# A change to a kernel

A Trainium2 kernel in raw Bass. Each change is traced through the code before it is run; then its result is given, and at the end why.

## The inputs

From the reference program:

~~~python
D_MODEL = 1024
BATCH = 1
SEQ = 512
DEPTH = 2
LRU_WIDTH = D_MODEL
LRU_BLOCKS = 8
LRU_BLOCK_W = LRU_WIDTH // LRU_BLOCKS
CONV_W = 4
LRU_C = 8.0
MLA_HEADS = 8
QK_NOPE = 128
QK_ROPE = 64
QK_HEAD = QK_NOPE + QK_ROPE
V_HEAD = D_MODEL // MLA_HEADS
Q_RANK = 256
KV_RANK = 128
ROPE_THETA = 10000.0
Q_BLOCK = 128
D_FF = -(-8 * D_MODEL // (3 * 256)) * 256
EPS = 1e-6
D_IN = LRU_WIDTH + Q_RANK + KV_RANK + QK_ROPE + 2 * D_MODEL
IN_SPLIT_POINTS = (LRU_WIDTH,
                   LRU_WIDTH + Q_RANK,
                   LRU_WIDTH + Q_RANK + KV_RANK,
                   LRU_WIDTH + Q_RANK + KV_RANK + QK_ROPE,
                   LRU_WIDTH + Q_RANK + KV_RANK + QK_ROPE + D_MODEL)
DEPTH_2 = 1
D_MIX = D_MODEL
MLSTM_WIDTH = D_MIX // 2
MLSTM_HEADS = 4
MLSTM_HEAD_DIM = MLSTM_WIDTH // MLSTM_HEADS
MLSTM_CHUNK = 64
CONV_WIDTH = 4
POOL_WIDTH = D_MIX - MLSTM_WIDTH
POOL_WINDOWS = (2, 4, 8, 16)
POOL_GROUPS = len(POOL_WINDOWS)
N_EXPERTS = 32
TOP_K = 4
def setup_inputs(seed=0):
    out = dict(first_inputs(seed))
    for name, value in second_inputs(seed + 1).items():
        if name != "x":
            out[name + "_2"] = value
    return out
def setup_inputs(seed=0):
    import zlib
    import numpy as np
    out = dict(_drawn_inputs(seed))
    spreads = {}
    factors = {'lru_ba': 8.0,
     'lru_bx': 4.388,
     'q_norm_g': 8.0,
     'kv_norm_g': 5.631,
     'ig_b_2': 64.0,
     'b_gate_2': 8.0,
     'b_up_2': 24.771,
     'b_down_2': 8.0,
     'head_norm_g_2': 2.855}
    for name, (base, spread) in spreads.items():
        noise = np.random.default_rng([zlib.crc32(name.encode()), seed]).standard_normal(out[name].shape)
        drawn = base * np.exp(spread * noise) if base else spread * noise
        out[name] = __import__('jax').numpy.asarray(drawn.astype(out[name].dtype))
    for name, factor in factors.items():
        out[name] = (out[name] * factor).astype(out[name].dtype)
    return out
~~~

## The kernel

This version passes the check below. Parts that the changes do not touch are left out, as marked.

~~~python
from contextlib import ExitStack
import numpy as np
import concourse.bass as bass
from concourse import mybir
F32 = mybir.dt.float32
F32R = mybir.dt.float32r
BF16 = mybir.dt.bfloat16
I32 = mybir.dt.int32
U32 = mybir.dt.uint32
ACT = mybir.ActivationFunctionType
ALU = mybir.AluOpType
AX = mybir.AxisListType
P = 128
D = 1024
S = 512
KD = D // P
NT = S // P
DEPTH = 2
HEADS = 8
NOPE, ROPE = 128, 64
QR, KVR = 256, 128
DFF = 2816
NF = DFF // P // 2
C_Q = D
C_KV = D + QR
C_KR = C_KV + KVR
C_GA = C_KR + ROPE
C_GB = C_GA + D
# ... lines 29 to 35 stand in the diff
K_MASK, K_TRI, K_LT = 390, 518, 646
K_INV, K_I32, K_I48 = 774, 790, 822
K_I64 = 892
NK = 1020
RAW_SLOTS, W_SLOTS = 4, 3
ADA_CHUNKS = 6 * D // 256
SLOT = 2048
class Signals:
    def __init__(self, nc, ctx, names, at, tag=""):
        self.sem = {n: ctx.enter_context(nc.semaphore(n + tag)) for n in names.split()}
        self.count = {n: 0 for n in self.sem}
        self.at, self.known = at, dict(at)
    def inc(self, name, number=None, also=(), n=1):
        self.count[name] += n
        for key in [(name, number), *also]:
            self.at[key] = (name, self.count[name])
        return self.sem[name], n
    def event(self, name, number=None):
        sem, value = self.known[name, number] if self.known else (next(iter(self.sem)), 1)
        return self.sem[sem], value
    def last(self, name):
        return self.sem[name], self.count[name]
# ... lines 58 to 66 left out
    for half in range(2):
# ... lines 68 to 80 left out
        self.sg, self.l, self.chunks, self.prev, self.used, self.hi = sg, l, chunks, prev, used, hi
# ... lines 82 to 129 left out
def column_sums(pe, out, sq, one, first, last):
    for t in range(NT):
        ins = pe.matmul(out[:, t:t + 1], sq[:, t * P:(t + 1) * P], one[:, 0:1], start=first and t == 0, stop=last, skip_group_check=True)
    return ins
def spread(pe, out, cols, ident):
    for t in range(NT):
        ins = pe.matmul(out[:, t * P:(t + 1) * P], cols[:, t:t + 1].broadcast_to([P, P]), ident, start=True, stop=True)
    return ins
def log1p(v, sg, sem, out, u, s, p):
    v.tensor_scalar(s, u, 2.0, None, ALU.add).then_inc(*sg.inc(sem))
    v.wait_ge(*sg.last(sem))
    v.reciprocal(s, s).then_inc(*sg.inc(sem))
# ... lines 142 to 151 left out
        v.tensor_scalar(out, out, 1.0 / n, None, ALU.add).then_inc(*sg.inc(sem))
        v.wait_ge(*sg.last(sem))
    v.scalar_tensor_tensor(out, out, 2.0, s, ALU.mult, ALU.mult).then_inc(*sg.inc(sem))
# ... lines 155 to 161 stand in the diff
        sp.wait_ge(*L.prev.sg.event("vec_used"))
    sp.dma_start(m["vec"][:], W["vecs"][l]).then_inc(*sg.inc("vec_in", n=16))
# ... lines 164 to 169 left out
    for n, (kind, i, _) in enumerate(L.chunks):
# ... lines 171 to 173 left out
        if n == 4:
            if L.prev:
                sp.wait_ge(*L.prev.sg.event("acc", FIRST_GROUP["fo", 2 * KD - 1]))
# ... lines 177 to 194 left out
        elif kind == "uq":
            parts = []
            for k in range(2):
                dst = raw[:, k * 1024:(k + 1) * 1024].rearrange("p (h n) -> p h n", h=4)
                src = w_uq[:, k, 4 * i:4 * i + 4, :]
# ... lines 200 to 209 left out
        else:
            half, j = divmod(i, KD)
            parts = [(raw[:, 0:NF * P].rearrange("p (k n) -> p k n", k=NF),
                      w_fo[:, half * NF:(half + 1) * NF, j * P:(j + 1) * P])]
        for dst, src in parts:
            sp.dma_start(dst, src).then_inc(*sg.inc(f"raw_in{slot}", also=[("raw", n)], n=16))
# ... lines 216 to 220 left out
SCALE = (NOPE + ROPE) ** -0.5
def layer_act(act, L, after, start, m, b):
    K, X, HH, sg = m["K"], m["X"], m["HH"], L.sg
    fed = [AHEAD if L.prev else 0]
# ... lines 225 to 227 left out
            fed[0] += 1
    def square(t, k):
# ... lines 230 to 235 stand in the diff
        elif L.prev:
            act.wait_ge(*L.prev.sg.event("stat", 2))
        else:
            act.wait_ge(*start.event("st_stat", KD - 1))
        out, sums = (m["rc"], b[4][:, 0:NT]) if t or L.prev else (m["rstd"], b[4][:])
        act.activation(out[:], sums, ACT.Sqrt, bias=K[:, eps:eps + 1], scale=1.0 / D).then_inc(*sg.inc("act_root", t))
        scale, shift = (8, 0) if t == 0 else (32, 24)
        act.wait_ge(*sg.event("ada_out", t))
        for k in range(KD):
            if t == 0 and not L.prev and k in (0, 4):
                feed(k // 4)
            act.wait_ge(*sg.event("dve_h", ("n", t, k)))
            if k >= 2:
                act.wait_ge(*sg.event("hl", (t, k - 2)))
            h = dict(scale=m["mod"][:, scale + k:scale + k + 1], bias=m["mod"][:, shift + k:shift + k + 1])
            act.activation(m["nh"][:, k % 2, :], m["nt"][:, k % 2, :], ACT.Identity, **h)
            act.activation(HH[:, k, :], m["nt"][:, k % 2, :], ACT.Identity, **h).then_inc(*sg.inc("act_hi", ("h", t, k)))
    norm(0, K_E6)
    act.wait_ge(*sg.event("absa"))
    act.activation(m["sm"][:, 8:16], m["sm"][:, 0:8], ACT.Exp, scale=-1.0).then_inc(*sg.inc("act_out", "expa"))
# ... lines 256 to 333 left out
    for h in range(-2, HEADS):
        if 0 <= h + 1 < HEADS:
            for q in Q_ORDER:
# ... lines 337 to 340 left out
                act.activation(m["P2"][:, (h + 1) % 2, P_AT[q]:P_AT[q] + w], score_bank(b, q), ACT.Exp,
                                       bias=m["nm"][:, n % 8:n % 8 + 1], scale=SCALE,
# ... lines 343 to 370 left out
    for q in range(2 * NF):
        half, j = divmod(q, NF)
# ... lines 373 to 392 left out
def layer_dve(v, L, after, start, m, b):
    f = lambda t: t.bitcast(F32)
    K, X, HH, HL, vec, mod, sg = m["K"], m["X"], m["HH"], m["HL"], m["vec"], m["mod"], L.sg
# ... lines 396 to 429 left out
    def norm(t):
        v.wait_ge(*sg.event("act_root", t))
        if t or L.prev:
            root = b[4]
            v.reciprocal(m["rc"][:], m["rc"][:]).then_inc(*sg.inc("dve_out", ("rc", t), also=[("rc", t)]))
            v.wait_ge(*sg.event("spread", t))
        else:
            root = m["rstd"]
# ... lines 438 to 448 left out
                v.tensor_tensor(HL[:, k - 1, :], m["nh"][:, (k - 1) % 2, :], f(HH)[:, k - 1, :],
                                ALU.subtract).then_inc(*sg.inc("dve_lo", ("h", t, k - 1), also=[("hl", (t, k - 1))]))
# ... lines 451 to 458 left out
    sm, hb = m["sm"], m["hb"]
# ... lines 460 to 553 left out
    for h in range(-2, HEADS):
        if 0 <= h + 1 < HEADS:
            for q in Q_ORDER:
                n = 4 * (h + 1) + q
                one = lambda t: m[t][:, n % 8:n % 8 + 1]
# ... lines 559 to 561 left out
                v.tensor_reduce(one("mx"), score_bank(b, q), AX.X, ALU.max).then_inc(*sg.inc("step_dve"))
                v.wait_ge(*sg.last("step_dve"))
                v.tensor_scalar(one("nm"), one("mx"), -SCALE, None, ALU.mult).then_inc(*sg.inc("dve_max", n, also=[("max", n)] + [("max", n - 2)] * (q == 2)))
        if h + 2 < HEADS:
# ... lines 566 to 569 left out
            v.tensor_tensor(m["qa"][:, a % 2, :], b[4][:], m["T"][:], ALU.mult).then_inc(*sg.inc("dve_qa", a, also=[("qa", a)]))
        if 0 <= h + 1 < HEADS:
            for q in Q_ORDER:
                n, w = 4 * (h + 1) + q, (q + 1) * P
                one = lambda t: m[t][:, n % 8:n % 8 + 1]
                v.wait_ge(*sg.event("act_exp", n))
                v.reciprocal(one("rec"), one("sum")).then_inc(*sg.inc("step_dve"))
                v.wait_ge(*sg.last("step_dve"))
                pp = m["P2"][:, (h + 1) % 2, P_AT[q]:P_AT[q] + w]
                v.tensor_scalar(pp, pp, one("rec"), None, ALU.mult).then_inc(*sg.inc("dve_p", n, also=[("p", n)]))
        if h >= 0:
            for kb in (2, 3):
# ... lines 582 to 585 left out
                v.tensor_copy(m["PT"][:, T_AT[kb]:T_AT[kb] + w], b[5 + kb % 2][:, 0:w]).then_inc(*sg.inc("dve_pt", (h, kb), also=[("pt", (h, kb))]))
# ... lines 587 to 589 left out
                feed(W_INDEX["out", h - 6])
            v.wait_ge(*sg.event("o", h))
            v.scalar_tensor_tensor(m["to"][:], m["tgb"][:, h, :], 1.0, b[7][:], ALU.add, ALU.mult).then_inc(*sg.inc("step_dve"))
# ... lines 593 to 598 stand in the diff
            k = (i * count + j) % KD
            v.wait_ge(*sg.event("acc", g + j))
            v.scalar_tensor_tensor(X[:, k, :], b[(g + j) % 4][:], mod[:, gain + k:gain + k + 1], X[:, k, :],
                                           ALU.mult, ALU.add).then_inc(*sg.inc("dve_free", g + j, also=[("free", g + j), *also]))
# ... lines 603 to 608 stand in the diff
    norm(1)
    for q in range(2 * NF):
        half, j = divmod(q, NF)
# ... lines 612 to 623 left out
        v.tensor_tensor(m["hidl"][:, j, :], fh, f(m["hidh"])[:, j, :], ALU.subtract).then_inc(*sg.inc("dve_lo", ("ff", q), also=[("ffl", q)]))
        if j == NF - 1:
            if half == 0 and not L.prev:
                v.wait_ge(*sg.event("ada_col", 15))
                modulate(b[7], 40, 48, ("vec_used", None))
            for jj in range(KD):
                feed(W_INDEX["fo", half * KD + jj] + 2)
                if half:
                    v.wait_ge(*sg.event("dve_free", FIRST_GROUP["fo", jj]))
                if half and jj == KD - 1:
# ... lines 634 to 639 stand in the diff
    one = K[:, K_ONE:K_ONE + P]
    def bank(g):
        if g >= 4:
            pe.wait_ge(*sg.event("free", g - 4))
        elif L.prev:
            pe.wait_ge(*L.prev.sg.event("free", GROUPS + g - 4))
        return b[g % 4]
# ... lines 647 to 657 stand in the diff
    def ada_columns(kind, i):
        r = L.ada_after.get((kind, i))
        if r is None:
# ... lines 661 to 665 left out
        for j in range(2):
            c = 2 * chunk + j
            ins = pe.matmul(b[7 if which == "own" else 6][:, c:c + 1], m["acc"][:, r % 2, j * P:(j + 1) * P], one[:, 0:1], start=True, stop=True)
        ins.then_inc(*sg.inc("pe_step", also=[("ada_col", r)]))
    def dense(kind, i, xh=HH, xl=HL, norm=None):
        n, g = W_INDEX[kind, i], FIRST_GROUP[kind, i]
        hi, lo = weights(n)
        for j in range(2):
            out = bank(g + j)
            for k in range(KD):
                c = k * 256 + j * P
                if norm is not None and j == 0:
                    pe.wait_ge(*sg.event("hl", (norm, k)))
                ins = split3(pe, out[:], hi[:, c:c + P], lo[:, c:c + P], xh[:, k, :], xl[:, k, :], k == 0, k == KD - 1)
            ins.then_inc(*sg.inc("pe_step", also=[("acc", g + j), *([("w_used", n)] if j else [])]))
# ... lines 681 to 716 left out
        ins = split3(pe, out[:], m["ckvh"][:, tok], m["ckvl"][:, tok], ukv_hi[:, c:c + 512], ukv_lo[:, c:c + 512], True, True)
# ... lines 718 to 723 left out
    for h in range(-2, HEADS):
# ... lines 725 to 737 left out
        if h + 2 < HEADS:
# ... lines 739 to 751 left out
            ins.then_inc(*sg.inc("pe_step", also=[("qr_acc", a)]))
# ... lines 753 to 755 left out
            ins.then_inc(*sg.inc("pe_step", also=[("kn_acc", a), *([("w_used", W_INDEX["uq", 0])] if a == 3 else []), *([("w_used", W_INDEX["uq", 1]), ("w_used", W_INDEX["ukv", 0])] if a == 7 else [])]))
        if h >= 0:
            for kb in range(4):
# ... lines 759 to 763 left out
                for q in range(kb, 4):
                    pe.wait_ge(*sg.event("p", 4 * h + q))
                    c = P_AT[q] + kb * P
                    ins = pe.transpose(b[5 + kb % 2][:, (q - kb) * P:(q - kb + 1) * P], m["P2"][:, h % 2, c:c + P], K[:, K_ID:K_ID + P])
                ins.then_inc(*sg.inc("pe_step", also=[("t", (h, kb))]))
# ... lines 769 to 774 left out
                                start=(kb == 0), stop=(kb == 3))
            ins.then_inc(*sg.inc("pe_step", also=[("o", h)]))
# ... lines 777 to 785 stand in the diff
            dense("fi", half * NF + j, norm=None if half or j else 1)
        for j in range(KD):
            i = half * KD + j
# ... lines 789 to 791 left out
            pe.wait_ge(*sg.event("ffl", half * NF + NF - 1))
            for k in range(NF):
                c = k * P
# ... lines 795 to 803 stand in the diff
    K = m["K"]
    if who == "sp":
        engine.dma_start(K[:], W["consts"][:, 0:K_KEPT]).then_inc(*sg.inc("st_k", n=16))
        engine.dma_start(m["mask0"][:], W["consts"][:, K_MASK:K_MASK + P]).then_inc(*sg.inc("st_k", n=16))
# ... lines 808 to 814 left out
    if who == "dve":
# ... lines 816 to 819 left out
        v.tensor_copy(m["idb"][:], K[:, K_ID:K_ID + P])
# ... lines 821 to 841 left out
        for t in range(0, 8):
            engine.wait_ge(*sg.event("st_xt", t))
            dst = m["X"][:, t, :]
# ... lines 845 to 897 left out
def tensors(nc, ctx):
    m = {}
    def at(name, kib, shape, dtype=F32):
        m[name] = nc.alloc_sbuf_tensor_at(name, [shape[0], *shape[1:]], dtype, offset=BASE + int(kib * KB))
# ... lines 902 to 939 left out
    at("fth", 172, [P, 2, S])
    at("fh", 176, [P, 2, S])
# ... lines 942 to 947 stand in the diff
    at("ang", 180, [P, S])
    at("rot", 182, [P, S])
# ... lines 950 to 955 left out
    o = up(int(202.125 * KB) + K_KEPT * 4)
    mix_tensors(at, o)
# ... lines 958 to 966 stand in the diff
BASE = 16512
def program(nc, W, at):
    with ExitStack() as ctx:
# ... lines 970 to 973 left out
        for l in range(DEPTH):
            sg = Signals(nc, ctx, LAYER_SIGNALS, at.setdefault(f"layer{l}", {}), f"_{l}")
            layers.append(Part(sg, l, layer_chunks(l), layers[-1] if l else None, "raw_used", "w_hi"))
        mix = Signals(nc, ctx, MIX_SIGNALS, at.setdefault("mix", {}))
        mixed = Part(mix, DEPTH, [(*c, True) for c in MIX_CHUNKS], layers[-1], "mix_used", "mix_hi")
# ... lines 979 to 982 left out
        W = dict(W, h2tok=nc.dram_tensor("h2_by_token", (S, D), F32).ap(),
                 ybuf=nc.dram_tensor("expert_results", ((MAXB + 1) * BLK, D), F32).ap(),
                 terms=nc.dram_tensor("bias_terms", (3, 96, D), BF16).ap())
# ... lines 986 to 995 left out
        def blocks(eng, who):
            eng.wait_ge(*route.event("bei"))
            return eng.value_load(m["bei"][0:1, NB:NB + 1], min_val=1, max_val=MAXB)
        def zero_results(pool, first, count):
            with pool.Fori(0, count) as i:
                rows = W["ybuf"][bass.ds((first + i) * BLK, BLK), :].rearrange("t (h n d) -> (t h) n d", h=2, d=P)
                zero = m["zero"][:].rearrange("p (o d) -> p o d", o=1).broadcast_to([P, NT, P])
# ... lines 1003 to 1043 left out
def constants():
    K = np.zeros((P, NK), np.float32)
    i = np.arange(P)
    K[:, K_ID:K_ID + P] = np.eye(P)
# ... lines 1048 to 1050 left out
    half = ROPE // 2
    K[:, K_INVF] = (np.float64(10000.0) ** (-(np.arange(half) * 2) / ROPE)).astype(np.float32)[i % half]
    K[:, K_SG] = np.where((i >= 64) & (i < 96), -1.0, 1.0)
    K[:, K_PH] = np.where(i < 64, np.pi / 2, 0.0)
    K[:, K_TRI:K_TRI + P] = i[None, :] >= i[:, None]
# ... lines 1056 to 1060 left out
    K[:, K_E6], K[:, K_E5] = 1e-6, 1e-5
    return K
def columns(v):
# ... lines 1064 to 1070 stand in the diff
    for at, name in ((V2_FIN, "final_norm_g"), (V2_N1, "norm1_g_2"), (V2_CW, "conv_w_2"), (V2_HN, "head_norm_g_2"),
                     (V2_PS, "pool_scale_2"), (V2_N2, "norm2_g_2")):
        c = columns(i[name])
        v[:, at:at + c.shape[1]] = c
# ... lines 1075 to 1078 left out
    v[:, V2_PM] = p % EXPERTS
# ... lines 1080 to 1085 left out
EXPERTS, TOP = 32, 4
BLK = 64
MAXB = S * TOP // BLK + EXPERTS
MIN_BLOCKS = S * TOP // BLK
V2_FIN, V2_N1, V2_CW, V2_HN, V2_PS, V2_N2, V2_IG, V2_FG, V2_TOK, V2_PM, V2_HALF = 0, 8, 16, 48, 52, 56, 64, 65, 66, 70, 71
NV2 = 72
# ... lines 1092 to 1094 left out
BESIDE_AT = {x: n for n, x in enumerate(sum(BESIDE, []))}
# ... lines 1096 to 1098 left out
def mix_groups():
    first, g = {}, 0
    for c in MIX_CHUNKS:
        first[c] = g
        g += MIX_GROUPS[c[0]]
    return first
MIX_FIRST = mix_groups()
MIX_SIGNALS = """mix_act mix_dve mix_pe mix_raw0 mix_raw1 mix_raw2 mix_raw3 mix_used mix_hi mix_small mix_free_act
    mix_free_dve mix_out_act mix_out_dve mix_router mix_bias mix_split mix_terms"""
def mix_program(engine, who, L, m, b, W):
    sg = L.sg
    f = lambda t: t.bitcast(F32)
    K, X, HH, HL, vec = m["K"], m["X"], m["HH"], m["HL"], m["vec2"]
    one = K[:, K_ONE:K_ONE + P]
    CC = len(MIX_CHUNKS)
    if who == "sp":
        sp = engine
        w_in, w_out = [W[n][0].rearrange("(k p) n -> p k n", p=P) for n in ("w_in_2", "w_out_2")]
        for n, (kind, i) in enumerate(MIX_CHUNKS):
            if n == RAW_SLOTS:
                sp.wait_ge(*L.prev.sg.event("dve_free", FIRST_GROUP["fo", 2 * KD - 1]))
                for dst, src in ((vec[:], W["vecs2"]), (m["tri"][:], W["consts"][:, K_TRI:K_TRI + P]),
                                 (m["inv"][:], W["consts"][:, K_INV:K_INV + 16])):
                    sp.dma_start(dst, src).then_inc(*sg.inc("mix_small", also=[("small", None)], n=16))
            if (kind, i) == ("u", 1):
                sp.wait_ge(*sg.event("pre", 7))
                sp.dma_start(m["pw"][:], W["pool_w_2"][0].rearrange("g c d -> c g d")).then_inc(*sg.inc("mix_small", "pw", n=16))
                sp.dma_start(m["wr"][:], W["w_router_2"][0].rearrange("(k p) e -> p k e", p=P)).then_inc(*sg.inc("mix_router", n=16))
                sp.dma_start(m["brow"][:], W["b_router_2"].broadcast_to([P, EXPERTS])).then_inc(*sg.inc("mix_router", also=[("router", None)], n=16))
            for e in L.raw_free(n):
                sp.wait_ge(*e)
            src = w_out[:, :, i * 256:(i + 1) * 256] if kind == "out" else \
                w_in[:, :, MIX_COLUMN[kind] + i * 256:MIX_COLUMN[kind] + i * 256 + 256]
            sp.dma_start(m["RAW"][:, L.raw(n), :].rearrange("p (k n) -> p k n", k=KD), src).then_inc(*sg.inc(f"mix_raw{L.raw(n)}", also=[("raw", n)], n=16))
        return
    if who == "pool":
        pool = engine
        pool.wait_ge(*sg.event("hl", KD - 1))
        for i, name in enumerate(("b_gate_2", "b_up_2", "b_down_2")):
            pool.dma_start(m["bf"][:, i, :], W[name][0].rearrange("e (q n) -> (e q) n", q=4)).then_inc(*sg.inc("mix_bias", also=[("bias", None)], n=16))
        pool.wait_ge(*sg.event("bias"))
        for j in range(3):
# ... lines 1141 to 1144 left out
            if j < 2:
                pool.tensor_tensor(m["bf"][:], m["bf"][:], m["bt"][:, j], ALU.subtract).then_inc(*sg.inc("mix_split", also=[("rest", j)]))
# ... lines 1147 to 1149 left out
    if who == "act":
        act = engine
        fed = [AHEAD]
        def feed(upto):
# ... lines 1154 to 1171 stand in the diff
        tanh_n = 0
        for n, (kind, i) in enumerate(MIX_CHUNKS):
            feed(n + 2)
            g = MIX_FIRST[kind, i]
            if kind == "qk":
                for j in range(2):
# ... lines 1178 to 1180 left out
                    act.activation(m["xpad"][:, j, 3:3 + S], b[(g + j) % 4][:], ACT.Copy).then_inc(*sg.inc("mix_free_act", also=[("free", g + j)]))
                for j in range(2):
# ... lines 1183 to 1185 left out
                    act.activation(m["stm"][:, j, :], m["qk"][:, 2 * i + j, :], ACT.Tanh, scale=0.5).then_inc(*sg.inc("mix_out_act", also=[("qkt", 2 * i + j)]))
            elif kind == "v":
                for j in range(4):
                    act.wait_ge(*sg.event("acc", g + j))
                    act.activation(m["v2"][:, j, 2 * i:2 * i + 2, 0:MD], b[(g + j) % 4][:, 0:256].rearrange("p (h c) -> p h c", h=2), ACT.Copy).then_inc(*sg.inc("mix_free_act", also=[("free", g + j)]))
                if i == 0:
                    act.wait_ge(*sg.event("row_abs"))
                    act.activation(m["row"][0:4, 2, :], m["row"][0:4, 1, :], ACT.Exp, scale=-1.0).then_inc(*sg.inc("mix_out_act", also=[("row_exp", None)]))
                else:
                    act.wait_ge(*sg.event("row_m"))
                    act.activation(m["row"][0:4, 2, :], m["row"][0:4, 1, :], ACT.Exp, scale=-1.0).then_inc(*sg.inc("mix_out_act", also=[("row_em", None)]))
# ... lines 1197 to 1238 left out
        for h in range(MH):
# ... lines 1240 to 1242 left out
            ins.then_inc(*sg.inc("mix_out_act", also=[("hn_act", h)]))
        for h in range(MH):
            act.wait_ge(*sg.event("ym", h))
            act.activation(HH[:, h, :], m["hm"][:, h, :], ACT.Copy).then_inc(*sg.inc("mix_out_act", also=[("ymh", h)]))
        def square(k):
            act.wait_ge(*sg.event("x2", k))
            if k >= 2:
                act.wait_ge(*sg.event("rsq_used", k - 2))
            act.activation(m["sq"][:, k % 2, :], X[:, k, :], ACT.Square).then_inc(*sg.inc("mix_out_act", also=[("rsq", k)]))
# ... lines 1252 to 1258 left out
    if who == "dve":
        v = engine
        fed = [AHEAD]
        def feed(upto):
            while fed[0] <= min(upto, CC - 1):
                low(v, m, L, fed[0])
                fed[0] += 1
# ... lines 1266 to 1292 stand in the diff
            g = MIX_FIRST[kind, i]
            if kind == "gate":
                v.wait_ge(*sg.event("acc", g))
                v.tensor_scalar(row(0), b[g % 4][0:4, :], vec[0:4, V2_IG:V2_IG + 1], None, ALU.add).then_inc(*sg.inc("mix_free_dve", also=[("free", g)]))
                v.wait_ge(*sg.event("acc", g + 1))
                v.tensor_scalar(row(5), b[(g + 1) % 4][0:4, :], vec[0:4, V2_FG:V2_FG + 1], None, ALU.add).then_inc(*sg.inc("mix_free_dve", also=[("free", g + 1)]))
                v.wait_ge(*sg.event("free", g + 1))
                v.tensor_scalar(row(3), row(5), -1.0, None, ALU.mult).then_inc(*sg.inc("mix_dve"))
                v.wait_ge(*sg.last("mix_dve"))
                v.tensor_tensor(row(1), row(5), row(3), ALU.max).then_inc(*sg.inc("mix_out_dve", also=[("row_abs", None)]))
            elif kind == "qk":
                for j in range(2):
                    blk = 2 * i + j
                    pre, pad = m["qk"][:, blk, :], m["xpad"][:, j, :]
                    cw = lambda t: vec[:, V2_CW + 8 * t + blk:V2_CW + 8 * t + blk + 1]
                    v.wait_ge(*sg.event("free", g + j))
                    v.tensor_scalar(pre, pad[:, 0:S], cw(0), None, ALU.mult).then_inc(*sg.inc("mix_dve"))
                    v.wait_ge(*sg.last("mix_dve"))
                    v.scalar_tensor_tensor(pre, pad[:, 1:1 + S], cw(1), pre, ALU.mult, ALU.add).then_inc(*sg.inc("mix_dve"))
                    v.wait_ge(*sg.last("mix_dve"))
                    v.scalar_tensor_tensor(pre, pad[:, 2:2 + S], cw(2), pre, ALU.mult, ALU.add).then_inc(*sg.inc("mix_dve"))
                    v.wait_ge(*sg.last("mix_dve"))
                    v.scalar_tensor_tensor(pre, pad[:, 3:3 + S], cw(3), pre, ALU.mult, ALU.add).then_inc(*sg.inc("mix_out_dve", also=[("pre", blk)]))
# ... lines 1316 to 1322 left out
                v.tensor_scalar(row(3), row(3), 0.0, None, ALU.max).then_inc(*sg.inc("mix_dve"))
                v.wait_ge(*sg.last("mix_dve"))
                v.tensor_tensor(row(3), row(3), row(1), ALU.add).then_inc(*sg.inc("mix_dve"))
                v.wait_ge(*sg.last("mix_dve"))
                v.tensor_scalar(row(3), row(3), -1.0, None, ALU.mult).then_inc(*sg.inc("mix_dve"))
# ... lines 1328 to 1330 left out
                v.tensor_tensor_scan(row(4), row(6), row(3), 0.0, ALU.mult, ALU.add).then_inc(*sg.inc("mix_dve"))
                v.wait_ge(*sg.last("mix_dve"))
                v.tensor_tensor(row(0), row(0), row(4), ALU.subtract).then_inc(*sg.inc("mix_dve"))
                v.wait_ge(*sg.last("mix_dve"))
                v.tensor_tensor_scan(row(5), row(0), row(0), 0.0, ALU.max, ALU.max).then_inc(*sg.inc("mix_dve"))
                v.wait_ge(*sg.last("mix_dve"))
                v.tensor_tensor(row(1), row(4), row(5), ALU.add).then_inc(*sg.inc("mix_out_dve", also=[("row_m", None)]))
# ... lines 1338 to 1348 left out
                v.tensor_copy(m["gcol"][:], b[5][:, 0:32]).then_inc(*sg.inc("mix_out_dve", also=[("gcol", None)]))
# ... lines 1350 to 1358 left out
        def pooled(gi):
            v.wait_ge(*sg.event("emptied", ("u", gi)))
            u = src = m["upad"][:, gi % 2, :]
            for d in range(gi + 1):
                to = m["spad"][:, d % 2, :]
                v.tensor_tensor(to[:, 16:16 + S], src[:, 16:16 + S], src[:, 16 - (1 << d):16 - (1 << d) + S], ALU.add).then_inc(*sg.inc("mix_dve"))
                v.wait_ge(*sg.last("mix_dve"))
                src = to
# ... lines 1367 to 1371 left out
            v.tensor_tensor(pl[:, 0:w], src[:, 16:16 + w], m["inv"][:, 0:w], ALU.mult).then_inc(*sg.inc("mix_dve"))
            v.wait_ge(*sg.last("mix_dve"))
            v.tensor_tensor(pl[:, 0:w], pl[:, 0:w], u[:, 16:16 + w], ALU.subtract).then_inc(*sg.inc("mix_out_dve", also=[("pooled", gi)]))
# ... lines 1375 to 1380 left out
                v.tensor_tensor(m["dnc"][:, two], den, m["gcol"][:, 16 + 8 * half + h:16 + 8 * half + h + 5:4], ALU.max).then_inc(*sg.inc("mix_dve"))
# ... lines 1382 to 1388 left out
                ins = v.scalar_tensor_tensor(m["dnc"][:, two], den, -1.0, m["dnc"][:, two], ALU.mult, ALU.max)
# ... lines 1390 to 1399 left out
            v.tensor_tensor(m["vv"][:, c], m["mv"][:, c, 1], m["dnc"][:, c], ALU.mult).then_inc(*sg.inc("mix_dve"))
            v.wait_ge(*sg.last("mix_dve"))
            v.tensor_tensor(m["vv"][:, c], m["vv"][:, c], m["dnc"][:, c], ALU.mult).then_inc(*sg.inc("mix_out_dve", also=[("spreads", None)]))
# ... lines 1403 to 1412 left out
        for j in range(3):
            v.wait_ge(*sg.event("yph", j))
            v.tensor_tensor(HL[:, 4 + j, :], m["yp"][:, j, :], f(HH)[:, 4 + j, :], ALU.subtract).then_inc(*sg.inc("mix_out_dve", also=[("ypl", j)]))
        centred(MH - 1)
        v.wait_ge(*sg.event("yph", 3))
        v.tensor_tensor(HL[:, 7, :], m["yp"][:, 3, :], f(HH)[:, 7, :], ALU.subtract).then_inc(*sg.inc("mix_out_dve", also=[("ypl", 3)]))
        v.wait_ge(*sg.event("rs_root"))
        v.reciprocal(m["rs16"][:], m["rs16"][:]).then_inc(*sg.inc("mix_out_dve", also=[("rs", None)]))
        v.wait_ge(*sg.event("rs"))
        for h in range(MH):
            for q in (0, 1):
                hc = m["hc"][:, h, q * P:(q + 1) * P]
                ins = v.tensor_scalar(hc, hc, m["rs16"][:, 4 * h + q:4 * h + q + 1], None, ALU.mult)
            ins.then_inc(*sg.inc("mix_out_dve", also=[("hn_dve", h)]))
        for h in range(MH + 1):
            if h < MH:
                v.wait_ge(*sg.event("turned", h))
                v.wait_ge(*sg.event("tho", h))
                v.tensor_tensor(m["hm"][:, h, :], b[4 + h][:], m["tho"][:, h, :], ALU.mult).then_inc(*sg.inc("mix_out_dve", also=[("ym", h)]))
# ... lines 1432 to 1437 stand in the diff
                k = 2 * i + j
# ... lines 1439 to 1454 stand in the diff
                pe.wait_ge(*sg.event("free", g - 4))
            else:
                pe.wait_ge(*L.prev.sg.event("free", GROUPS + g - 4))
            return b[g % 4]
        def scored(k):
# ... lines 1460 to 1469 stand in the diff
            return m["WHI"][:, L.w(n), :], m["WLO"][:, L.w(n), :]
        for kind, i in MIX_CHUNKS[:MIX_AT["u", 0]]:
            n, g = MIX_AT[kind, i], MIX_FIRST[kind, i]
            hi, lo = weights(kind, i)
            for j in range(MIX_GROUPS[kind]):
                o = bank(g + j)
                for k in range(KD):
                    if kind == "v":
                        tok = slice(j * P, (j + 1) * P)
                        ins = split3(pe, o[:, 0:256], HH[:, k, tok], HL[:, k, tok], hi[:, k * 256:(k + 1) * 256],
                                     lo[:, k * 256:(k + 1) * 256], k == 0, k == KD - 1)
                    else:
                        c = k * 256 + j * (4 if kind == "gate" else P)
                        if n == 0 and j == 0:
                            pe.wait_ge(*sg.event("hl", k))
                        ins = split3(pe, o[:], hi[:, c:c + P], lo[:, c:c + P], HH[:, k, :], HL[:, k, :], k == 0, k == KD - 1)
                ins.then_inc(*sg.inc("mix_pe", also=[("acc", g + j), *([("w_used", n)] if j == MIX_GROUPS[kind] - 1 else [])]))
        ident = K[:, K_ID:K_ID + P]
# ... lines 1488 to 1491 left out
        ins.then_inc(*sg.inc("mix_pe", also=[("gcol_t", None)]))
# ... lines 1493 to 1553 left out
        def out_part(k, half):
# ... lines 1555 to 1562 left out
            for j in range(4):
                d = 4 + j if half == 0 else j
                pe.wait_ge(*sg.event("yml" if half else "ypl", j))
                c = d * 256 + (k % 2) * P
                ins = split3(pe, b[k % 4][:], hi[:, c:c + P], lo[:, c:c + P], HH[:, d, :], HL[:, d, :], d == 4, d == 3)
            if half:
                ins.then_inc(*sg.inc("mix_pe", also=[("out", k), *([("w_used", MIX_AT["out", k // 2])] if k % 2 else [])]))
        def turn(h):
# ... lines 1571 to 1574 left out
            ins.then_inc(*sg.inc("mix_pe", also=[("turned", h)]))
# ... lines 1576 to 1584 left out
        for k in range(KD):
            if k >= 4:
                out_part(k, 0)
            out_part(k, 1)
            if k >= 3:
# ... lines 1590 to 1595 stand in the diff
    at("qk", 128, [P, KD, S])
    at("hm", 128, [P, MH, S])
    at("v2", 144, [P, NT, MH, V_COL])
# ... lines 1599 to 1607 left out
    at("spad", 191.25, [P, 2, S + 16])
    at("bf", 186.25, [P, 3, 256])
    at("bt", 189.25, [P, 3, 3, 256], BF16)
# ... lines 1611 to 1617 stand in the diff
        for n in shape[1:]:
            size *= n
        o += (size + 31) // 32 * 32
# ... lines 1621 to 1630 left out
class LoopSignals(Signals):
    def total(self, sem):
        return self.known.get(("total", sem), ("", 1))[1]
    def value(self, name, number=None):
        return self.known.get((name, number), ("", 1))[1]
# ... lines 1636 to 1638 left out
    def event(self, name, number=None, loop=None, back=0):
        if not self.known:
            return self.sem["mo_pe"], loop + 1
        sem, value = self.known[name, number]
        total = self.total(sem)
        return self.sem[sem], loop * total + (value + total * ((sem in MOE_SEEDED) - back))
def route_program(engine, who, sg, m, b, W, mo, mix):
    K, X, vec = m["K"], m["X"], m["vec2"]
    one = K[:, K_ONE:K_ONE + P]
    ident = K[:, K_ID:K_ID + P]
    if who == "sp":
        sp = engine
        sp.wait_ge(*mix.event("out", KD - 1))
        for dst, src in ((m["lt"][:], W["consts"][:, K_LT:K_LT + P]), (m["i32"][:], W["consts"][:, K_I32:K_I32 + EXPERTS]),
                         (m["i48"][:], W["consts"][:, K_I48:K_I48 + NB + 1]), (m["i64"][:], W["consts"][:, K_I64:K_I64 + P])):
# ... lines 1654 to 1663 left out
    if who == "act":
# ... lines 1665 to 1670 left out
        for g in range(8):
            t, half = g // 2, slice((g % 2) * 512, (g % 2 + 1) * 512)
# ... lines 1673 to 1679 left out
        for t in range(NT):
            ins = act.activation(m["gates"][:, 4 * t:4 * t + 4], m["mxm"][:, 8 * t:8 * t + 4], ACT.Exp,
                                 bias=m["nmx"][:, t:t + 1], accum_out=m["gs"][:, t:t + 1])
        ins.then_inc(*sg.inc("ro_act", "gexp", also=[("gexp", None)]))
        act.drain().then_inc(mo.sem["mo_act"], mo.total("mo_act"))
    if who == "dve":
        v = engine
        L, mx, mi = m["L"], m["mxm"], m["mi"]
# ... lines 1688 to 1859 left out
                sp.wait_ge(*sg.event("used", c, loop=i, back=1)).then_inc(sg.sem[f"mo_raw{c}"], 16)
# ... lines 1861 to 1871 left out
            sp.wait_ge(*sg.event("used", c, loop=count, back=1)).then_inc(sg.sem[f"mo_raw{c}"], 16)
# ... lines 1873 to 1897 left out
def moe_dve(v, sg, m, b, count):
    gc, uc, th, hh = m["gc"][:], m["uc"][:], m["th"][:], m["hh"][:]
# ... lines 1900 to 1915 left out
def moe_pe(pe, sg, m, b, count):
# ... lines 1917 to 1919 left out
    def bias(out, sel, w):
# ... lines 1921 to 1969 left out
    turn(b[6], m["hh"]).then_inc(sg.sem["mo_last"], 1)
# ... lines 1971 to 1976 left out
        ins = products(c, b[2], m["hT"])
# ... lines 1978 to 2073 left out
    at = {}
    for _ in range(2):
        nc = _bacc.Bacc("TRN2", target_bir_lowering=False, num_devices=1)
        W = {n: nc.dram_tensor(n, a.shape, mybir.dt.from_np(a.dtype), kind="ExternalInput").ap() for n, a in arrays.items()}
# ... lines 2078 to 2081 left out
~~~

## The check

Each version is built for the chip and then run in the instruction-level simulator with its race detector on. The run must end, and the outputs must be finite and agree with the reference within bounds. A version can fail by a data race, a semaphore race, a deadlock, NaN or inf, wrong values, a read of memory that it has not written, or a refusal by the build. The simulator fills memory that was never written with NaN and refuses most reads of bytes that still belong to an earlier tile.

## Change 1, to the kernel above

~~~diff
--- before.py
+++ after.py
@@ -29,7 +29,7 @@
 KB = 1024
 LRU_C = 8.0
 V_BADA, V_CW, V_CB, V_BA, V_BX, V_AP, V_QG, V_KVG = 0, 48, 80, 88, 96, 104, 112, 114
-NVEC = 115
+V_FIN, NVEC = 115, 123
 K_ID, K_J2, K_ONE = 0, 128, 256
 K_INVF, K_SG, K_PH, K_E6, K_E5, K_MOD = 384, 385, 386, 387, 388, 389
 K_KEPT = 390
@@ -155,7 +155,7 @@
     v.wait_ge(*sg.last(sem))
 LAYER_SIGNALS = """step_act step_dve raw_in0 raw_in1 raw_in2 raw_in3 vec_in lruw_in raw_used w_hi pe_step
     act_free dve_free act_out dve_out act_sq act_root act_hi dve_h dve_lo act_exp act_pt act_qk
-    dve_max dve_p dve_qa dve_pt dve_y ada_out"""
+    dve_max dve_p dve_qa dve_pt dve_y dve_sum ada_out"""
 def layer_loads(sp, L, start, m, W):
     sg, l = L.sg, L.l
     if L.prev:
@@ -230,6 +230,10 @@
         if (t, k) >= (1, 2):
             act.wait_ge(*sg.event("sq_used", (t, k - 2) if k >= 2 else (t - 1, KD - 2 + k)))
         act.activation(m["sq"][:, k % 2, :], X[:, k, :], ACT.Square).then_inc(*sg.inc("act_sq", (t, k)))
+        if t == 2 and L.l == DEPTH - 1:
+            if k >= 2:
+                act.wait_ge(*sg.event("sqg_used", k - 2))
+            act.activation(m["sqg"][:, k % 2, :], X[:, k, :], ACT.Square, scale=m["vec"][:, V_FIN + k:V_FIN + k + 1]).then_inc(*sg.inc("act_sq", ("g", k)))
     def norm(t, eps):
         if t:
             act.wait_ge(*sg.event("stat", t))
@@ -593,6 +597,21 @@
             v.wait_ge(*sg.last("step_dve"))
             v.tensor_tensor(m["ya"][:, h, :], m["ya"][:, h, :], m["to"][:], ALU.add).then_inc(*sg.inc("dve_y", h, also=[("y", h)]))
     low_y(HEADS - 1)
+    def add_square(t, k):
+        if not 0 < k < KD - 1:
+            return
+        sets = [("sq", "sums", t, "sq_used", lambda n: (t, n), (t, k))]
+        if t == 2 and L.l == DEPTH - 1:
+            sets.append(("sqg", "sumg", "g", "sqg_used", lambda n: n, ("g", k)))
+        for src, dst, key, used, number, squared in sets:
+            v.wait_ge(*sg.event("act_sq", squared))
+            if k > 1:
+                v.wait_ge(*sg.event("summed", (key, k - 1)))
+            elif t == 2 and key == 2:
+                v.wait_ge(*sg.event("stat", 1))
+            before = m[src][:, 0, :] if k == 1 else m[dst][:]
+            v.tensor_tensor(m[dst][:], before, m[src][:, k % 2, :], ALU.add).then_inc(
+                *sg.inc("dve_sum", also=[("summed", (key, k)), (used, number(k)), *([(used, number(0))] if k == 1 else [])]))
     def residual(kind, i, count, gain, also=()):
         g = FIRST_GROUP[kind, i]
         for j in range(count):
@@ -603,6 +622,8 @@
     for i in range(4):
         feed(W_INDEX["out", i] + 2)
         residual("out", i, 2, 16, [("x", None)])
+        for k in (2 * i - 1, 2 * i):
+            add_square(1, k)
     if not L.prev:
         v.wait_ge(*sg.event("ada_col", 11))
         modulate(b[7], 34, 40, ("ada_out", 1))
@@ -634,6 +655,8 @@
                     for n in range(AHEAD):
                         low(v, m, after, n)
                 residual("fo", half * KD + jj, 1, 40)
+                if half:
+                    add_square(2, jj - 1)
     v.wait_ge(*sg.event("dve_free", FIRST_GROUP["fo", 2 * KD - 1]))
 def layer_pe(pe, L, m, b):
     K, HH, HL, sg = m["K"], m["HH"], m["HL"], L.sg
@@ -647,11 +670,21 @@
     def weights(n):
         pe.wait_ge(*sg.event("w", n))
         return m["WHI"][:, L.w(n), :], m["WLO"][:, L.w(n), :]
-    def stat(t, blocks):
-        for k in blocks:
-            pe.wait_ge(*sg.event("act_sq", (t, k)))
-            ins = column_sums(pe, b[4], m["sq"][:, k % 2, :], one, k == 0, k == KD - 1)
-            ins.then_inc(*sg.inc("pe_step", also=[("sq_used", (t, k)), *([("stat", t)] if k == KD - 1 else [])]))
+    def stat(t):
+        k = KD - 1
+        both = t == 2 and L.l == DEPTH - 1
+        pe.wait_ge(*sg.event("summed", (t, k - 1)))
+        column_sums(pe, b[4][:, 0:NT], m["sums"], one, True, False)
+        if both:
+            pe.wait_ge(*sg.event("summed", ("g", k - 1)))
+            column_sums(pe, b[4][:, NT:2 * NT], m["sumg"], one, False, False)
+        pe.wait_ge(*sg.event("act_sq", (t, k)))
+        ins = column_sums(pe, b[4][:, 0:NT], m["sq"][:, k % 2, :], one, False, True)
+        if both:
+            ins.then_inc(*sg.inc("pe_step", also=[("sums", t)]))
+            pe.wait_ge(*sg.event("act_sq", ("g", k)))
+            ins = column_sums(pe, b[4][:, NT:2 * NT], m["sqg"][:, k % 2, :], one, False, True)
+        ins.then_inc(*sg.inc("pe_step", also=[("sq_used", (t, k)), ("stat", t)]))
     def root(t):
         pe.wait_ge(*sg.event("rc", t))
         spread(pe, b[4], m["rc"], K[:, K_ID:K_ID + P]).then_inc(*sg.inc("pe_step", also=[("spread", t)]))
@@ -777,9 +810,7 @@
     pe.wait_ge(*sg.event("yl", KD - 1))
     for i in range(4):
         dense("out", i, m["yh"], m["yl"])
-        if i:
-            stat(1, (2 * i - 2, 2 * i - 1))
-    stat(1, (KD - 2, KD - 1))
+    stat(1)
     root(1)
     for half in range(2):
         for j in range(NF):
@@ -795,9 +826,7 @@
                 ins = split3(pe, out[:], hi[:, c:c + P], lo[:, c:c + P], m["hidh"][:, k, :], m["hidl"][:, k, :], k == 0, k == NF - 1)
             ins.then_inc(*sg.inc("pe_step", also=[("acc", g), ("w_used", n)]))
             ada_columns("fo", i)
-            if half and j >= 2:
-                stat(2, (j - 2,))
-    stat(2, (KD - 2, KD - 1))
+    stat(2)
 ADA_DVE = [i for i in range(FIRST_ADA) if i % 3]
 START_SIGNALS = "st_sq st_stat st_x st_k st_c st_pos st_dve st_xt st_ev st_sin st_eva st_ada " + " ".join(f"st_w{i}" for i in range(FIRST_ADA))
 def start_program(engine, who, sg, m, b, W):
@@ -942,6 +971,9 @@
     at("nt", 180, [P, 2, S])
     at("nh", 184, [P, 2, S])
     at("rstd", 188, [P, S])
+    at("sums", 188, [P, S])
+    at("sqg", 180, [P, 2, S])
+    at("sumg", 184, [P, S])
     at("sq", 190, [P, 2, S])
     at("posi", 176, [P, S], I32)
     at("posf", 178, [P, S])
@@ -958,9 +990,14 @@
     moe_tensors(at)
     for name, n, dt in (("vec", NVEC, F32), ("mod", 48, F32), ("acc", 512, F32), ("idb", P, BF16), ("maskb", P, BF16),
                         ("c", 8, F32), ("sm", 48, F32), ("hb", 32, F32), ("mx", 8, F32), ("nm", 8, F32),
-                        ("sum", 8, F32), ("rec", 8, F32), ("rc", 4, F32), ("warm", 1, F32), ("zero", P, F32)):
+                        ("sum", 8, F32), ("rec", 8, F32), ("rc", 4, F32), ("zero", P, F32)):
         shape = [P, 2, 256] if name == "acc" else [P, n]
         at(name, o / KB, shape, dt)
+        if name == "sm":
+            at("rc2", o / KB, [P, NT])
+            at("gsum", (o + 32) / KB, [P, NT])
+        if name == "rc":
+            at("warm", (o + 16) / KB, [P, 1])
         o += up(n * (2 if dt == BF16 else 4))
     assert BASE + o <= 229368, o
     return m
@@ -1064,7 +1101,7 @@
     return np.ascontiguousarray(np.asarray(v).reshape(-1, P).T)
 def layer_vectors(i, l):
     parts = [i["b_ada"][l], i["conv_w"][l], i["conv_b"][l], i["lru_ba"][l], i["lru_bx"][l], i["lru_a_param"][l],
-             i["q_norm_g"][l], i["kv_norm_g"][l]]
+             i["q_norm_g"][l], i["kv_norm_g"][l], i["final_norm_g"]]
     return np.concatenate([columns(p) for p in parts], axis=1)
 def block_vectors(i):
     v = np.zeros((P, NV2), np.float32)
@@ -1154,18 +1191,10 @@
             while fed[0] <= min(upto, CC - 1):
                 high(act, m, L, fed[0])
                 fed[0] += 1
-        for t in range(2):
-            if t:
-                for k in range(KD):
-                    act.wait_ge(*sg.event("x1", k))
-                    if k >= 2:
-                        act.wait_ge(*sg.event("sq_used", k - 2))
-                    act.activation(m["sq"][:, k % 2, :], X[:, k, :], ACT.Square).then_inc(*sg.inc("mix_out_act", also=[("sq", k)]))
-                act.wait_ge(*sg.event("stat"))
-            else:
-                act.wait_ge(*L.prev.sg.event("stat", 2))
-            e = K_E5 if t else K_E6
-            act.activation(m["rc"][:], b[4 + t][:, 0:NT], ACT.Sqrt, bias=K[:, e:e + 1], scale=1.0 / D).then_inc(*sg.inc("mix_out_act", also=[("root", t)]))
+        act.wait_ge(*L.prev.sg.event("sums", 2))
+        act.activation(m["rc"][:], b[4][:, 0:NT], ACT.Sqrt, bias=K[:, K_E6:K_E6 + 1], scale=1.0 / D).then_inc(*sg.inc("mix_out_act", also=[("root", 0)]))
+        act.wait_ge(*sg.event("gsum"))
+        act.activation(m["rc2"][:], m["gsum"][:], ACT.Sqrt, bias=K[:, K_E5:K_E5 + 1], scale=1.0 / D).then_inc(*sg.inc("mix_out_act", also=[("root", 1)]))
         for k in range(KD):
             act.wait_ge(*sg.event("h", k))
             act.activation(HH[:, k, :], m["nh"][:, k % 2, :], ACT.Copy).then_inc(*sg.inc("mix_out_act", also=[("hh", k)]))
@@ -1266,27 +1295,36 @@
         v.wait_ge(*sg.event("small"))
         v.tensor_scalar(vec[:, V2_HN:V2_HN + 4], vec[:, V2_HN:V2_HN + 4], 0.5, None, ALU.mult).then_inc(*sg.inc("mix_dve"))
         v.wait_ge(*sg.last("mix_dve"))
-        for t in range(2):
-            v.wait_ge(*sg.event("root", t))
-            v.reciprocal(m["rc"][:], m["rc"][:]).then_inc(*sg.inc("mix_out_dve", also=[("rc", t)]))
-            v.wait_ge(*sg.event("spread", t))
-            if t == 0:
-                for k in range(KD):
-                    v.scalar_tensor_tensor(X[:, k, :], X[:, k, :], vec[:, V2_FIN + k:V2_FIN + k + 1], b[4][:],
-                                           ALU.mult, ALU.mult).then_inc(*sg.inc("mix_out_dve", also=[("x1", k)]))
-                continue
-            for k in range(KD + 1):
-                if k < KD:
-                    if k >= 2:
-                        v.wait_ge(*sg.event("hh", k - 2))
-                        v.wait_ge(*sg.event("hl", k - 2))
-                    v.scalar_tensor_tensor(m["nh"][:, k % 2, :], X[:, k, :], vec[:, V2_N1 + k:V2_N1 + k + 1], b[5][:],
-                                           ALU.mult, ALU.mult).then_inc(*sg.inc("mix_out_dve", also=[("h", k)]))
-                if k:
-                    v.wait_ge(*sg.event("h", k - 1))
-                    v.wait_ge(*sg.event("hh", k - 1))
-                    v.tensor_tensor(HL[:, k - 1, :], m["nh"][:, (k - 1) % 2, :], f(HH)[:, k - 1, :],
-                                    ALU.subtract).then_inc(*sg.inc("mix_out_dve", also=[("hl", k - 1)]))
+        v.tensor_tensor(m["gg"][:], vec[:, V2_FIN:V2_FIN + KD], vec[:, V2_N1:V2_N1 + KD], ALU.mult).then_inc(*sg.inc("mix_dve"))
+        v.wait_ge(*sg.last("mix_dve"))
+        v.wait_ge(*sg.event("root", 0))
+        v.reciprocal(m["rc"][:], m["rc"][:]).then_inc(*sg.inc("mix_out_dve", also=[("rc", 0)]))
+        v.wait_ge(*L.prev.sg.event("stat", 2))
+        v.wait_ge(*sg.event("rc", 0))
+        v.tensor_tensor(m["gsum"][:], b[4][:, NT:2 * NT], m["rc"][:], ALU.mult).then_inc(*sg.inc("mix_dve"))
+        v.wait_ge(*sg.last("mix_dve"))
+        v.tensor_tensor(m["gsum"][:], m["gsum"][:], m["rc"][:], ALU.mult).then_inc(*sg.inc("mix_out_dve", also=[("gsum", None)]))
+        v.wait_ge(*sg.event("root", 1))
+        v.reciprocal(m["rc2"][:], m["rc2"][:]).then_inc(*sg.inc("mix_dve"))
+        v.wait_ge(*sg.last("mix_dve"))
+        v.tensor_tensor(m["rc2"][:], m["rc2"][:], m["rc"][:], ALU.mult).then_inc(*sg.inc("mix_out_dve", also=[("rc", 1)]))
+        v.wait_ge(*sg.event("spread", 1))
+        for k in range(KD + 1):
+            if k < KD:
+                if k >= 2:
+                    v.wait_ge(*sg.event("hh", k - 2))
+                    v.wait_ge(*sg.event("hl", k - 2))
+                v.scalar_tensor_tensor(m["nh"][:, k % 2, :], X[:, k, :], m["gg"][:, k:k + 1], b[5][:],
+                                       ALU.mult, ALU.mult).then_inc(*sg.inc("mix_out_dve", also=[("h", k)]))
+            if k:
+                v.wait_ge(*sg.event("h", k - 1))
+                v.wait_ge(*sg.event("hh", k - 1))
+                v.tensor_tensor(HL[:, k - 1, :], m["nh"][:, (k - 1) % 2, :], f(HH)[:, k - 1, :],
+                                ALU.subtract).then_inc(*sg.inc("mix_out_dve", also=[("hl", k - 1)]))
+        v.wait_ge(*sg.event("spread", 0))
+        for k in range(KD):
+            v.scalar_tensor_tensor(X[:, k, :], X[:, k, :], vec[:, V2_FIN + k:V2_FIN + k + 1], b[4][:],
+                                   ALU.mult, ALU.mult).then_inc(*sg.inc("mix_out_dve", also=[("x1", k)]))
         row = lambda r: m["row"][0:4, r, :]
         for n, (kind, i) in enumerate(MIX_CHUNKS):
             feed(n + 2)
@@ -1432,6 +1470,13 @@
             if h:
                 v.wait_ge(*sg.event("ymh", h - 1))
                 v.tensor_tensor(HL[:, h - 1, :], m["hm"][:, h - 1, :], f(HH)[:, h - 1, :], ALU.subtract).then_inc(*sg.inc("mix_out_dve", also=[("yml", h - 1)]))
+        def add_square(k):
+            v.wait_ge(*sg.event("rsq", k))
+            if k > 1:
+                v.wait_ge(*sg.event("summed", k - 1))
+            before = m["sq"][:, 0, :] if k == 1 else m["sums"][:]
+            v.tensor_tensor(m["sums"][:], before, m["sq"][:, k % 2, :], ALU.add).then_inc(
+                *sg.inc("mix_out_dve", also=[("summed", k), ("rsq_used", k), *([("rsq_used", 0)] if k == 1 else [])]))
         for i in range(4):
             feed(MIX_AT["out", i] + 2)
             for j in range(2):
@@ -1439,16 +1484,15 @@
                 v.wait_ge(*sg.event("out", k))
                 v.wait_ge(*sg.event("x1", k))
                 v.tensor_tensor(X[:, k, :], X[:, k, :], b[k % 4][:], ALU.add).then_inc(*sg.inc("mix_free_dve", also=[("x2", k)]))
+                if k >= 2:
+                    add_square(k - 1)
     if who == "pe":
         pe = engine
         def root(t):
             pe.wait_ge(*sg.event("rc", t))
-            spread(pe, b[4 + t], m["rc"], K[:, K_ID:K_ID + P]).then_inc(*sg.inc("mix_pe", also=[("spread", t)]))
+            spread(pe, b[4 + t], m["rc2" if t else "rc"], K[:, K_ID:K_ID + P]).then_inc(*sg.inc("mix_pe", also=[("spread", t)]))
+        pe.wait_ge(*sg.event("gsum"))
         root(0)
-        for k in range(KD):
-            pe.wait_ge(*sg.event("sq", k))
-            ins = column_sums(pe, b[5], m["sq"][:, k % 2, :], one, k == 0, k == KD - 1)
-            ins.then_inc(*sg.inc("mix_pe", also=[("sq_used", k), *([("stat", None)] if k == KD - 1 else [])]))
         root(1)
         def bank(g):
             if g >= 4:
@@ -1460,10 +1504,10 @@
             pe.wait_ge(*sg.event("x2", k))
             for t in range(NT):
                 pe.matmul(b[4 + t][:, 0:EXPERTS], X[:, k, t * P:(t + 1) * P], m["wr"][:, k, :], start=(k == 0), stop=(k == KD - 1), skip_group_check=True)
-            pe.wait_ge(*sg.event("rsq", k))
+        def squares(of, last):
             for t in range(NT):
-                ins = pe.matmul(b[4 + t][:, EXPERTS:EXPERTS + 1], m["sq"][:, k % 2, t * P:(t + 1) * P], one[:, 0:1], start=False, stop=(k == KD - 1), skip_group_check=True)
-            ins.then_inc(*sg.inc("mix_pe", also=[("rsq_used", k), *([("logits", None)] if k == KD - 1 else [])]))
+                ins = pe.matmul(b[4 + t][:, EXPERTS:EXPERTS + 1], of[:, t * P:(t + 1) * P], one[:, 0:1], start=False, stop=last, skip_group_check=True)
+            return ins
         def weights(kind, i):
             n = MIX_AT[kind, i]
             pe.wait_ge(*sg.event("w", n))
@@ -1590,6 +1634,10 @@
                 scored(k - 3)
         for k in range(KD - 3, KD):
             scored(k)
+        pe.wait_ge(*sg.event("summed", KD - 2))
+        squares(m["sums"], False)
+        pe.wait_ge(*sg.event("rsq", KD - 1))
+        squares(m["sq"][:, (KD - 1) % 2, :], True).then_inc(*sg.inc("mix_pe", also=[("logits", None)]))
 def score_place(b, s):
     return [b[4][:], b[5][:, 0:3 * P], b[4][:, 0:2 * P], b[5][:, 3 * P:S]][s]
 def mix_tensors(at, tail):
@@ -1611,7 +1659,7 @@
     at("pw", 195.375, [P, 4, P])
     at("pl", 198.125, [P, 2, S])
     o = tail
-    for name, shape in (("vec2", [P, NV2]), ("tri", [P, P]), ("inv", [P, 16]), ("gcol", [P, 32]), ("st6", [P, 4, 6]), ("mv", [P, 16, 2]), ("dnc", [P, 16]), ("vv", [P, 16]), ("rs16", [P, 16]),
+    for name, shape in (("vec2", [P, NV2]), ("gg", [P, KD]), ("tri", [P, P]), ("inv", [P, 16]), ("gcol", [P, 32]), ("st6", [P, 4, 6]), ("mv", [P, 16, 2]), ("dnc", [P, 16]), ("vv", [P, 16]), ("rs16", [P, 16]),
                         ("wr", [P, KD, EXPERTS]), ("brow", [P, EXPERTS])):
         at(name, o / KB, shape)
         size = 4
~~~

### Trace

1. Hunks in order.
   - NVEC grows from 115 to 123, with V_FIN = 115.
   - Layer semaphore `dve_sum` is added.
   - ACT in the last layer adds squares scaled by `m["vec"]` into `sqg`, with waits on `sqg_used`.
   - DVE gains `add_square`, which sums squares into `sums` and `sumg`. It is called after the `out` residuals and the second-half `fo` residuals.
   - PE `stat(t)` now multiplies `sums`, then the last square, into b[4] columns 0..3. In the last layer columns 4..7 are used too, with a new event "sums".
   - Tensors: `sums` at 188, `sqg` at 180, `sumg` at 184, `rc2`/`gsum` inside `sm`, `warm` after `rc`.
   - The host packs `final_norm_g` into the layer vectors.
   - Mix ACT/DVE/PE: both norms are taken from b[4], `gg` is new, and x1 moves after h.
   - The router squares are summed by DVE into `sums`.
   - `gg` [P, 8] is inserted after `vec2` in the mix tail.

2. `sq` slots. `square(1,2)` waits `sq_used` (1,0), which `add_square(1,1)` gives together with (1,1). k = 2..6 each give their own, and (1,7) comes from `stat`. `square(2,0)` needs (1,6) and `square(2,1)` needs (1,7). All eight have a producer.

3. Does the DVE wait stall? `add_square(2, jj - 1)` runs after residual jj and waits `act_sq` (2, jj-1), whose X came from residual jj-1. For k from 3 on, `square(2,k)` needs `add_square(2,k-2)`, which runs after residual k-1. At k = 2: residual 2 is done, then add 1 waits square 1, which waits nothing later. At jj = 7 it is add 6. No cycle shows; the ACT loop bodies are left out.

4. `sums` reuse. At t = 2, k = 1 the branch `v.wait_ge(*sg.event("stat", 1))` orders the write after PE's read in `stat(1)`. In layer 1 at t = 1, the earlier `act_root` 0 follows the previous "stat" 2. The g path reads `sqg` slots 0 and 1 after `act_sq` ("g",1). `sqg` and `sumg` lie on `nt`/`nh`, whose norm(1) uses precede every half-1 `fo` residual.

5. Accumulation in b[4]. The first matmul has start, which clears the bank's written bits. Columns 1..7 then overwrite at their first write, and the second pass adds. Values agree with the Trainium skill's rule that `first_mm` clears the whole bank and later matmuls overwrite where the bit is clear.

6. Who reads b[4] meanwhile? PE signals `also=[("sums", t)]`, then waits `act_sq` ("g",7) and writes `b[4][:, NT:2 * NT]`. Mix ACT does `act.wait_ge(*L.prev.sg.event("sums", 2))` and reads `b[4][:, 0:NT]`. ACT issues g 7 before that wait, so PE's four `sqg` matmuls can run while ACT reads the same bank on the same partitions. The columns are disjoint, but the Trainium skill's PSUM page says two engines on one bank and quadrant collide even at disjoint columns. No line orders the two. This is a bank conflict.

7. New operand `scale=m["vec"][:, V_FIN + k:...]`: who else writes these bytes? `mix_tensors(at, o)` receives the same `o` from which the loop then places `vec`, with only `moe_tensors(at)` between them. So `vec` spans tail bytes 0..492, and V_FIN+7 = 122 sits at bytes 488..492.

8. The mix tail from the same `o`: `vec2` is 72·4 = 288 bytes, `gg` 32 bytes at 288, `tri` 128·4 = 512 bytes at 320..832. All are multiples of 32, so no padding intervenes. `tri` therefore covers the V_FIN columns from 115 to 122 (bytes 460..492).

9. When is `tri` loaded? At n == RAW_SLOTS SP does `sp.wait_ge(*L.prev.sg.event("dve_free", FIRST_GROUP["fo", 2 * KD - 1]))` and then DMAs `vec2`, `tri` and `inv`. That event is the completion of residual k = 7. ACT's square of X[:, 7, :], plain and then g, can only begin after that same residual. So the ACT read of `vec` column 122 and the DMA write of bytes 320..832 are both released by one event, with nothing between them. `raw_free(3)` precedes it, but raw slots 0..3 concern weight splits, not the g square. Before the change the same wait protected `mod`, whose last reader is that residual; the new reader comes after it. This is a data race on SBUF.

10. How would it land? A DMA has a fixed cost near 2 µs by the Trainium skill. ACT runs one 512-element square first and the g square next, so the read may win in time and keep its value. Otherwise a 0/1 of the triangle replaces a gain. In either case the accesses stay unordered.

11. Remaining mix places.
    - `rc2` and `gsum` in `sm` lie beyond 2.7 KiB into the tail, past `brow` (about 2.6 KiB), so neither is overwritten by these loads.
    - DVE reads b[4] columns 4..7 after "stat" 2, and after "root" 0, so ACT has finished.
    - PE `root(0)` waits `gsum` before overwriting b[4].
    - x1 now follows h. It writes X after "stat" 2, so after the ACT squares, and x2 waits x1.
    - `nh` slot 0 lies on `sumg`, whose PE read ends before "stat" 2.

12. Router. `squares(m["sums"], False)` waits `summed` 6, and the last square waits `rsq` 7. `rsq_used` 0..6 come from `add_square`. b[4+t] column 32 was cleared by the k = 0 start, so the first write overwrites and the second adds. `bf`/`bt` overlap `sums` and `sq`; their closing waits are left out.

13. Two unordered pairs stand: SP's `tri` DMA against ACT's read of `vec` column 122, and ACT's b[4] read against PE's `sqg` matmuls. The first overlaps in bytes on every schedule and needs no particular timing to be unordered. The forecast is that the race detector stops this version, most likely on the `vec`/`tri` bytes.

Verdict before the run: it fails with a data race (chance of passing: 4 in 100).

### Result

The version was refused by the build.

~~~text
AssertionError: SBUF tensor warm_209 offset=228816 not aligned to 32
  line 2127, in kernel: program(nc, W, at)
  line 1007, in program: m = tensors(nc, ctx)
  line 1000, in tensors: at("warm", (o + 16) / KB, [P, 1])
  line 930, in at: m[name] = nc.alloc_sbuf_tensor_at(name, [shape[0], *shape[1:]], dtype, offset=BASE + int(kib * KB))
~~~

## Trying a fix

The message refuses `warm_209` at byte 228816, because SBUF tensors placed by `alloc_sbuf_tensor_at`, as called here, must start on a multiple of 32. `BASE` is 16512 and the `rc` slot starts at 228800. The change's line `at("warm", (o + 16) / KB, [P, 1])` adds 16, and 228816 leaves remainder 16. The two new overlays in `sm`, `rc2` at `o` and `gsum` at `o + 32`, are aligned. Giving `warm` its own slot again would not fit: `rc` ends at 228832, `zero` then reaches 229344, and 32 more bytes give 229376, above the bound 229368. The repair must therefore keep `warm` in the padding behind the four columns of `rc`. A five-column tensor starting at `o` is aligned, and its column 4 is exactly the intended word.

~~~diff
--- before.py
+++ after.py
@@ -998,5 +998,6 @@
             at("gsum", (o + 32) / KB, [P, NT])
         if name == "rc":
-            at("warm", (o + 16) / KB, [P, 1])
+            at("warm", o / KB, [P, 5])
+            m["warm"] = m["warm"][:, 4:5]
         o += up(n * (2 if dt == BF16 else 4))
     assert BASE + o <= 229368, o
~~~

The base becomes 228800, a multiple of 32, while `warm` still names bytes 228816 to 228820 and the space total stays 229344. A small risk is a left-out use of `warm` that needs a tensor rather than a slice. The larger risk is what the refusal hid: steps 6 and 9 of the trace find an unordered `b[4]` read and an unordered `tri` load over `vec`. A data race is likely to appear next. Chance of passing: 8 in 100.

The patched version failed with a data race.

~~~text
RaceCondition: Single-core race (core 0)
WRITE(tri_124) without proper synchronization with prior op READ(vec_194) which is Activation instruction #659, but this WRITE is only synchronized with Activation instructions through #657. The current op is SDMA packets on HWDGE queue of SP (qSPDynamicHW) engines 0,1,2,3,4,5,6,7,8,9,10,11,12,13,14,15 (#252 on engine 0).
Prior Instruction I-2535 : ACT Activation wait:S[dve_sum_1]>=16 out=[dt.float32@sqg_93_set+512:[[1024, 128], [1, 512]]] in=[dt.float32@X_49_set+3584:[[4096, 128], [1, 512]], 0, dt.float32@vec_194_set+122:[[123, 128], [1, 1]], 0] func=ActivationFunctionType.Square  update:S[act_sq_1]++1
[cut]
~~~

### A second try, on top of the first

The first fault is gone: the build passes `warm`, and a race it hid now shows, the one steps 7 to 9 found. The write to `tri_124` is an SP DMA; `vec_194` is read at element 122 by Activation #659, the scaled square of `X` chunk 7, but the DMA is synchronized only through #657. `vec` covers tail bytes 0 to 492. After `vec2` (288) and `gg` (32), `tri` covers 320 to 832, hence columns 115 to 122. SP waits only for the residual of chunk 7, which releases both accesses. SP must also wait for `act_sq` of `("g", KD - 1)`, the last read, which needs no spare bytes. The same slip, a wait that ends before the new g work, is in the mix ACT wait on `sums` (step 6); `stat` 2 covers PE's last `sqg` matmul.

~~~diff
--- before.py
+++ after.py
@@ -1156,4 +1156,5 @@
             if n == RAW_SLOTS:
                 sp.wait_ge(*L.prev.sg.event("dve_free", FIRST_GROUP["fo", 2 * KD - 1]))
+                sp.wait_ge(*L.prev.sg.event("act_sq", ("g", KD - 1)))
                 for dst, src in ((vec[:], W["vecs2"]), (m["tri"][:], W["consts"][:, K_TRI:K_TRI + P]),
                                  (m["inv"][:], W["consts"][:, K_INV:K_INV + 16])):
@@ -1193,5 +1194,5 @@
                 high(act, m, L, fed[0])
                 fed[0] += 1
-        act.wait_ge(*L.prev.sg.event("sums", 2))
+        act.wait_ge(*L.prev.sg.event("stat", 2))
         act.activation(m["rc"][:], b[4][:, 0:NT], ACT.Sqrt, bias=K[:, K_E6:K_E6 + 1], scale=1.0 / D).then_inc(*sg.inc("mix_out_act", also=[("root", 0)]))
         act.wait_ge(*sg.event("gsum"))
~~~

The square of `("g", 7)` is the last increment of `act_sq` and the last read of `vec`, so its wait orders every small DMA behind those reads. ACT needs nothing from these DMAs before it, and `stat` 2 needs nothing from mix ACT, so no cycle arises. What remains is a hidden fault in left-out lines, likely where `sums` shares bytes with `bf` and `bt`, or a value bound after the merged norms. Chance of passing: 80 in 100.

The patched version passed the check.

The run confirms that the build accepts the place of `warm` and that the simulator's race detector finds no race; it shows nothing of a chip. The first try's "must therefore" is too strong: any 32-byte-aligned bytes that are free while `warm` is in use would also serve. That the g square of chunk 7 is the last read of `vec` rests partly on left-out lines. The mix ACT wait on `stat` 2 was not tested alone; it gives up the overlap of that root with PE's last `sqg` matmuls. `vec2` and `inv` now wait for the g square too, which only `tri` needs. The 229376 assumes that the left-out `up` rounds to 32.

## Why change 1 failed

The build refuses an SBUF tensor placed by `alloc_sbuf_tensor_at`, as called here, when its absolute start is off the 32-byte grid. Before the change, `("warm", 1, F32)` had its own list entry, so the rounded `o` kept it on the grid. Growing `vec` from 460 to 492 bytes takes one more unit.

The hidden race has another rule: an overlay may be loaded only after the last reader of its bytes. The residual wait met that until the g square was added behind it.

On a chip. The build refuses this version, so no program exists and nothing reaches a chip.

The trace in hindsight. No step visited the new placement of `warm`. Step 1 noted "`warm` after `rc`" and step 11 went on to `rc2` and `gsum` only, so it was assumed that any byte offset may carry a tensor. The printed `o += (size + 31) // 32 * 32` in the mix tail shows a 32-byte grid, and `(o + 16)` leaves it. The byte sum of the other tail, which was not formed although it ends 24 bytes below the limit, could have led to that line.

Step 13 ranked races first, but a refusal comes before any run. Once the build passed, the first race reported was the one of step 9. The bank conflict of step 6 follows from the printed lines, but no run showed it by itself. The patched version orders both pairs.

To carry over. When a change places an SBUF tensor at an offset worked out by hand, compute its absolute byte offset, base included, and test it against the 32-byte grid that this builder demands, before looking at ordering.
